# A change to a kernel

A Trainium2 kernel in raw Bass. Each change is traced through the code before it is run; then its result is given, and at the end why.

## The inputs

From the reference program:

~~~python
D_MODEL = 1024
BATCH = 1
SEQ = 512
DEPTH = 1
CONV_WIDTH = D_MODEL // 2
CONV_KERNEL = 31
N_HEADS = 8
HEAD_DIM = 64
ATT_WIDTH = N_HEADS * HEAD_DIM
N_BRANCH = 2
D_FF = -(-8 * D_MODEL // (3 * 256)) * 256
IN_COLS = 2 * CONV_WIDTH + 3 * ATT_WIDTH + N_BRANCH * D_MODEL
Q_BLOCK = 128
EPS = 1e-6
RET_HEADS = 8
RET_HEAD_DIM = 64
RET_WIDTH = RET_HEADS * RET_HEAD_DIM
RET_CHUNK = 128
MLA_HEADS = 8
MLA_NOPE_DIM = 64
MLA_ROPE_DIM = 32
MLA_V_DIM = 64
MLA_Q_RANK = 256
MLA_KV_RANK = 128
MLA_WIDTH = MLA_HEADS * MLA_V_DIM
MIX_WIDTH = RET_WIDTH + MLA_WIDTH
IN_WIDTH = 4 * RET_WIDTH + MLA_Q_RANK + MLA_KV_RANK + MLA_ROPE_DIM
D_FF_2 = 2816
CONV_WIDTH_2 = 3
ROPE_BASE = 10000.0
_drawn_inputs = setup_inputs
def setup_inputs(seed=0):
    out = dict(first_inputs(seed))
    for name, value in second_inputs(seed + 1).items():
        if name != "x":
            out[name + "_2"] = value
    return out
def setup_inputs(seed=0):
    import zlib
    import numpy as np
    out = dict(_drawn_inputs(seed))
    spreads = {}
    factors = {'pre_mix_g': 3.869,
     'post_mix_g': 3.693,
     'pre_ffn_g': 3.872,
     'post_ffn_g': 5.016,
     'conv_b': 4.258,
     'conv_ln_g': 6.907,
     'conv_ln_b': 7.653,
     'attn_norm_w_2': 3.933,
     'ret_gn_w_2': 8.0,
     'mla_q_norm_w_2': 8.0,
     'mla_kv_norm_w_2': 8.0,
     'ffn_norm_w_2': 13.995,
     'conv_b_2': 27.351,
     'final_norm_w_2': 8.355}
    for name, (base, spread) in spreads.items():
        noise = np.random.default_rng([zlib.crc32(name.encode()), seed]).standard_normal(out[name].shape)
        drawn = base * np.exp(spread * noise) if base else spread * noise
        out[name] = __import__('jax').numpy.asarray(drawn.astype(out[name].dtype))
    for name, factor in factors.items():
        out[name] = (out[name] * factor).astype(out[name].dtype)
    return out
~~~

## The kernel

This version passes the check below. Parts that the changes do not touch are left out, as marked.

~~~python
from contextlib import ExitStack
import numpy as np
import concourse.bass as bass
from concourse import mybir
F32 = mybir.dt.float32
F32R = mybir.dt.float32r
I32 = mybir.dt.int32
ACT = mybir.ActivationFunctionType
ALU = mybir.AluOpType
AX = mybir.AxisListType
P = 128
S = 512
# ... lines 13 to 17 left out
PAIRS = HEADS // 2
# ... lines 19 to 25 left out
STAGES = [
# ... lines 27 to 30 left out
    ("up_v", 2, 1), ("up_q", 4, 2), ("up_k", 2, 1), ("mix_out2", 4, 8),
# ... lines 32 to 67 left out
class Stage:
    def __init__(self, name, groups, chunks, first):
        self.name, self.n, self.kc, self.g0, self.next = name, groups, chunks, first, None
# ... lines 71 to 83 left out
def build(nc, dram, out):
    st = plan()
# ... lines 86 to 92 left out
    h_hi, h_lo = (fixed(f"h_{p}", [P, DC, S], F32R) for p in ("hi", "lo"))
# ... lines 94 to 128 left out
    h_f = [at(f"h_f{s}", 86.5 + 2 * s, [P, S]) for s in range(2)]
# ... lines 130 to 161 left out
    names = """in_const in_mats in_round in_vec in_x0 in_x1 in_lag in_pos ada_f0 ada_f1 ada_f2 ada_f3 ada_f4 ada_f5 ada_f6 ada_f7 ada_a0 ada_a1 raw_full0 raw_full1
        rounded c_act ada0_prod ada0_tree shift0_sum ada0_step scale0_sum mod0_cols mod0_done gain_first pads gain_done
        w_hi_done w_lo_done tile_done group_free
        sq_done sum_done stat_done ms_done rs_done tn_done hf_done made_hi made_lo upd_step x_even x_odd
# ... lines 166 to 176 left out
    with ExitStack() as ctx:
        sem = {n: ctx.enter_context(nc.semaphore(n)) for n in names}
# ... lines 179 to 200 left out
        def _(sp):
            sp.dma_start(small[:, :], dram["small"]).then_inc(sem["in_const"], 16)
            sp.dma_start(vec[:, :], dram["vec"]).then_inc(sem["in_vec"], 16)
            def load(stage, k, slot):
                g = stage.g0 + k
# ... lines 206 to 249 left out
            sp.wait_ge(sem["made_lo"], MADE["attn2"])
# ... lines 251 to 255 left out
            for name in ["ret_qk", "ret_val", "latent", "ret_gate", "up_v", "up_q", "up_k", "mix_out2",
# ... lines 257 to 263 left out
        def _(pe):
# ... lines 265 to 297 left out
                    last.then_inc(sem["tile_done"], 1)
# ... lines 299 to 309 left out
                            last.then_inc(sem["tile_done"], 1)
            def weights(g):
                pe.wait_ge(sem["w_lo_done"], g + 1)
                if positive(g - 1):
                    pe.wait_ge(sem["group_free"], g - 1)
# ... lines 315 to 318 left out
            def gemm(stage, x_hi, x_lo, k0=0, rows=False, ready=None, ada=0, per=0, steps=None, beside=None):
                def group(i, s, first=False):
                    for r in range(per):
                        mod_column(ada + (2 * i + s) * per + r, r if per > 1 else s)
                    weights(stage.g0 + 2 * i + s)
# ... lines 324 to 369 left out
            def first_products(g, k):
                if k == 0:
                    weights(g)
                if g == 0:
                    pe.wait_ge(sem["made_lo"], MADE["pre_mix"] + k + 1)
                for t in range(2):
                    for n, (w, xv) in enumerate(((w_hi, h_hi), (w_lo, h_hi), (w_hi, h_lo))):
# ... lines 377 to 379 left out
                        last.then_inc(sem["tile_done"], 1)
# ... lines 381 to 398 left out
            gemm(st["glu"], h_hi, h_lo, ada=0, per=1, steps=(1, 2))
            gemm(st["qk"], h_hi, h_lo, ada=4, per=2)
            gemm(st["val"], h_hi, h_lo, rows=True, ada=12, per=2)
            def head(i, s):
# ... lines 403 to 408 left out
                weights(st["gate"].g0 + n)
                tile(st["gate"], s, 0, h_hi, h_lo)
                tile(st["gate"], s, 1, h_hi, h_lo, passes=range(1))
# ... lines 412 to 421 left out
                tile(st["gate"], s, 1, h_hi, h_lo, passes=range(1, PASSES))
# ... lines 423 to 436 left out
            gemm(st["att_out"], h_hi, h_lo, k0=4, ready=("osp_lo", 0, 0), steps=(0, 1))
            stat_sum("conv_ln")
            gemm(st["att_out"], h_hi, h_lo, k0=4, steps=(1, 2))
            gemm(st["conv_out"], h_hi, h_lo, ready=("made_lo", MADE["conv"], 0))
# ... lines 441 to 443 left out
            for r, n in enumerate(FFN_PARTS):
                gemm(st[f"ffn_in{r}"], h_hi, h_lo, ready=("made_lo", MADE["pre_ffn"], 0) if r == 0 else None)
                gemm(st[f"ffn_out{r}"], mid_hi, mid_lo, ready=("mid_lo_done", 8 + PART_AT[r], 0))
            stat_sum("post_ffn")
            weights(st["ret_qk"].g0)
            first_group(st["ret_qk"], h_hi, h_lo, 0, ("made_lo", MADE["attn2"], 0))
            weights(st["ret_qk"].g0 + 1)
            tile(st["ret_qk"], 1, 0, h_hi, h_lo, passes=range(1))
            stat_sum("attn2")
            tile(st["ret_qk"], 1, 0, h_hi, h_lo, passes=range(1, PASSES))
            tile(st["ret_qk"], 1, 1, h_hi, h_lo)
            gemm(st["ret_qk"], h_hi, h_lo, steps=(1, 2))
            gemm(st["ret_val"], h_hi, h_lo, rows=True)
            for i, (stage, k) in enumerate(((st["latent"], 0), (st["latent"], 1), (st["ret_gate"], 0), (st["ret_gate"], 1))):
                for s in range(2):
                    rows, n = slice(HD * s, HD * s + HD), 2 * i + s
                    if s == 0:
                        pe.wait_ge(sem["qk_lo"], 2 * PAIRS + 2 * i + 2)
                    if n == 0:
                        pe.wait_ge(sem["ms_done"], 6)
                    scores(z, rows, rows, 0, 1, stage_hi, stage_lo, False).then_inc(sem["rz_done"], 1)
                    if s == 0:
                        weights(stage.g0 + k)
                    tile(stage, k, s, h_hi, h_lo)
                    if s == 0:
                        pe.wait_ge(sem["v_lo"], PAIRS + i + 1)
                    if n:
                        pe.wait_ge(sem["ro_evac"], n)
                    pe.wait_ge(sem["rp_lo"], n + 1)
                    values(o_ps, stage_hi, stage_lo, 2, t_hi, t_lo).then_inc(sem["ro_done"], 1)
            pe.wait_ge(sem["ro_evac"], HEADS)
            stat_chunks("c_kv")
            stat_chunks("c_q", z[:, 0:S])
            gemm(st["up_v"], lat_hi, lat_lo, k0=2, rows=True, ready=("made_lo", MADE["lat"], 0))
            for k in range(PAIRS):
                c = PAIRS - 1 - k
                if k:
                    pe.wait_ge(sem["ms_done"], 8 + k)
                mm(o_ps, block_mean[:, :], rqk[:, c, :], start=True, stop=True).then_inc(sem["gn_mean"], 1)
                weights(st["up_q"].g0 + k)
                if k == 0:
                    for c in range(2):
                        pe.wait_ge(sem["made_lo"], MADE["lat"] + 1 + c + 1)
                tile(st["up_q"], k % 2, 0, lat_hi, lat_lo)
                pe.wait_ge(sem["gn_sq"], k + 1)
# ... lines 489 to 495 stand in the diff
                    pe.wait_ge(sem["mtl"], 2 * i + s - 1)
                for t in range(QB):
                    a, w = ROW_AT[t], ROW_W[t]
                    for n, (qq, kk) in enumerate(((m_hi, m_hi), (m_hi, m_lo), (m_lo, m_hi))):
                        mm(z2[s][:, a:a + w], qq[0:96, s, t * P:(t + 1) * P], kk[0:96, 2 + s, 0:w],
                           start=(n == 0), stop=(n == 2), skip_group_check=True)
                    last = mm(z2[s][:, a + w - P:a + w], ident_r, mask_qk_r, start=False, stop=True, skip_group_check=True)
                last.then_inc(sem["mz_done"], 1)
            def mla_transpose(i, s):
                pe.wait_ge(sem["pn_done"], 2 * i + s + 1)
                for kb in range(QB):
                    for t in range(kb, QB):
                        a = BLOCK_AT[kb] + (t - kb) * P
                        last = nc.tensor.transpose(z2[s][:, a:a + P], mp[s][:, ROW_AT[t] + kb * P:ROW_AT[t] + (kb + 1) * P],
                                                   ident[:, :])
                last.then_inc(sem["mt_done"], 1)
            def mla_values(i, s):
                if s == 0:
                    pe.wait_ge(sem["mv_lo"], i + 1)
                pe.wait_ge(sem["mtl"], 2 * i + s + 1)
                values(o2[s], m_hi, m_lo, 4, r_hi[s], mt_lo[s]).then_inc(sem["mo_done"], 1)
            def mla_period(i):
                mla_scores(i, 0)
                mla_transpose(i - 1, 1)
                mla_values(i - 1, 0)
                mla_scores(i, 1)
                mla_transpose(i, 0)
# ... lines 523 to 528 stand in the diff
                mla_period(i)
            mla_transpose(PAIRS - 1, 1)
            mla_values(PAIRS - 1, 0)
            mla_values(PAIRS - 1, 1)
            pe.wait_ge(sem["mo_evac"], HEADS)
            pe.wait_ge(sem["made_lo"], MADE["gn"] + PAIRS)
            gemm(st["mix_out2"], h_hi, h_lo, ready=("mos_lo", 0, PAIRS))
            for r, n in enumerate(FFN_PARTS):
                if r == 0:
                    gemm(st["up0"], xg_hi, xg_lo, ready=("made_lo", MADE["ffn2"], 0), beside=lambda: stat_sum("ffn2"))
                else:
                    gemm(st[f"up{r}"], xg_hi, xg_lo)
                gemm(st[f"down{r}"], mid_hi, mid_lo, ready=("mid_lo_done", 8 + FC + PART_AT[r], 0))
            stat_sum("final")
        @block.scalar
        def _(act):
            A = nc.scalar.activation
            hf = [0]
            norms = [0]
            def apart(n):
                A(spare[:, n:n + 1], small[:, 0:1], ACT.Copy)
            def split_hi(stage, k, slot, half):
                g = stage.g0 + k
                act.wait_ge(raw_full[slot], 16 * (stage.g0 // 2 + half + 1))
                if positive(g - 1):
                    act.wait_ge(sem["tile_done"], 2 * g - 2)
                A(w_hi[slot][:, 0:stage.kc, :], raw[slot][:, 0:stage.kc, :], ACT.Copy).then_inc(sem["w_hi_done"], 1)
            def run(stage, evac, early=False):
                def step(i, s, final=False):
                    def ahead():
                        if early:
                            if not final:
                                split_hi(stage, 2 * i + s + 2, s, i + 1)
                            elif s == 0:
                                split_hi(stage.next, 0, 0, 0)
                        elif not (final and s):
                            split_hi(stage, 2 * i + s + 1, 1 - s, i + s)
                        elif stage.next:
                            split_hi(stage.next, 0, 0, 0)
                        return final
                    evac(i, s, 2 * i + s, ahead)
                n = stage.n // 2
                if n == 2:
                    step(0, 0)
                    step(0, 1)
                elif n > 2:
                    with act.Fori(0, n - 1) as i:
                        step(i, 0)
                        step(i, 1)
                step(n - 1, 0, True)
                step(n - 1, 1, True)
            def arrived(stage, k, t):
                act.wait_ge(sem["tile_done"], 2 * (stage.g0 + k) + t + 1)
            def free(stage, k, ins_of):
                if positive(stage.g0 + k):
                    act.wait_ge(sem["group_free"], stage.g0 + k)
                ins_of().then_inc(sem["group_free"], 1)
# ... lines 586 to 607 left out
            def made(m, dst, shift=None, func=None):
                src = t_n[m % 2]
                act.wait_ge(sem["tn_done"], normed(m))
                if func is not None:
                    if m >= 2:
                        act.wait_ge(sem["made_lo"], m - 1)
                    A(h_f[m % 2][:, :], src[:, :], func, bias=shift).then_inc(sem["hf_done"], 1)
                    hf[0] += 1
                    act.wait_ge(sem["hf_done"], hf[0])
                    src, shift = h_f[m % 2], None
                if shift is None:
                    A(dst, src[:, :], ACT.Copy).then_inc(sem["made_hi"], 1)
                else:
                    A(dst, src[:, :], ACT.Identity, bias=shift).then_inc(sem["made_hi"], 1)
# ... lines 622 to 639 left out
            for c in range(DC):
# ... lines 641 to 647 left out
                made(MADE["pre_mix"] + c, h_hi[:, c, :], mod[:, c:c + 1])
            act.wait_ge(sem["in_round"], 16)
            A(rounded[:, :, :], const_raw[:, :, :], ACT.Copy).then_inc(sem["rounded"], 1)
            def glu(i, s, k, ahead):
# ... lines 652 to 655 left out
                arrived(st["glu"], k, 1)
                if positive(k - 1):
                    act.wait_ge(sem["group_free"], k - 1)
                A(glu_sig[s][:, :], bank[2 * s + 1], ACT.Sigmoid).then_inc(sem["sig_done"], 1)
            def qk(i, s, k, ahead):
                ahead()
                arrived(st["qk"], k, 0)
                A(qkT[:, 2 * k, :], bank[2 * s], ACT.Copy)
                arrived(st["qk"], k, 1)
                free(st["qk"], k, lambda: A(qkT[:, 2 * k + 1, :], bank[2 * s + 1], ACT.Copy))
            def rows_of(stage, dst):
                def evac(i, s, k, ahead):
                    ahead()
                    cols = slice(256 * k, 256 * k + 256)
                    arrived(stage, k, 0)
                    A(dst[:, 0:2, cols], bank[2 * s].rearrange("p (b n) -> p b n", b=2), ACT.Copy)
                    arrived(stage, k, 1)
                    free(stage, k, lambda: A(dst[:, 2:4, cols], bank[2 * s + 1].rearrange("p (b n) -> p b n", b=2), ACT.Copy))
                return evac
            run(st["glu"], glu)
            run(st["qk"], qk)
            run(st["val"], rows_of(st["val"], v_rows))
# ... lines 678 to 682 left out
            def head(i, s, n, ahead):
                rows, g = slice(HD * s, HD * s + HD), st["gate"].g0 + n
# ... lines 685 to 695 left out
                arrived(st["gate"], n, 0)
# ... lines 697 to 705 left out
                arrived(st["gate"], n, 1)
# ... lines 707 to 711 left out
            act.wait_ge(sem["group_free"], st["gate"].g0)
            stage_qk(0, qkT, qkT)
            run(st["gate"], head)
            act.wait_ge(sem["o_evac"], HEADS)
            for c in range(4):
                A(h_hi[:, 4 + c, :], qkT[:, c, :], ACT.Copy).then_inc(sem["osp_hi"], 1)
            act.wait_ge(sem["mean_ps"], 1)
            A(mean[:, :], o_ps, ACT.Copy, scale=1.0 / (4 * P)).then_inc(sem["mean_done"], 1)
            def att_out(i, s, k, ahead):
                if k < 3:
                    ahead()
                if k == 0:
                    act.wait_ge(sem["group_free"], st["att_out"].g0)
# ... lines 725 to 730 left out
                else:
                    for c in range(4):
                        made(MADE["conv"] + c, h_hi[:, c, :], col("conv_ln_b", c), ACT.Silu)
                    ahead()
                    A(gates[:, 0:DC, :], gates[:, 0:DC, :], ACT.Sigmoid).then_inc(sem["gate_sig"], 1)
            run(st["att_out"], att_out)
# ... lines 737 to 742 left out
            def to_y(stage, norm=None):
                def evac(i, s, k, ahead):
                    ahead()
                    for t in range(2):
                        n = 2 * k + t
                        arrived(stage, k, t)
# ... lines 749 to 756 left out
            def squares_after(stage, norm, of):
                def evac(i, s, k, ahead):
                    ahead()
                    act.wait_ge(sem["group_free"], stage.g0 + k + 1)
                    squares(norm, of, lambda c: None, [2 * k, 2 * k + 1])
                return evac
            run(st["conv_out"], merged)
            run(st["mix_out"], to_y(st["mix_out"], "post_mix"))
# ... lines 765 to 770 left out
            for c in range(DC):
                made(MADE["pre_ffn"] + c, h_hi[:, c, :], mod[:, 3 * DC + c:3 * DC + c + 1])
            def gated(stage):
                def evac(i, s, k, ahead):
                    ahead()
                    arrived(stage, k, 0)
                    act.wait_ge(sem["group_free"], stage.g0 + k - 1)
                    A(act_a[s][:, :], bank[2 * s], ACT.Silu).then_inc(sem["mid_silu"], 1)
                    act.wait_ge(sem["group_free"], stage.g0 + k + 1)
# ... lines 780 to 782 left out
            for r in range(3):
                run(st[f"ffn_in{r}"], gated(st[f"ffn_in{r}"]))
# ... lines 785 to 788 left out
                run(st[f"ffn_out{r}"], (to_y(st["ffn_out0"]), lambda i, s, k, ahead: ahead(),
                                        squares_after(st["ffn_out2"], "post_ffn", lambda c: y[:, c, :]))[r])
            norm_rstd("post_ffn", D)
            for c in range(DC):
                squares("attn2", lambda c: x[:, c, :], x_chunk(DC // 2), [c])
                A(h_hi[:, c, :], x[:, c, :], ACT.Copy, scale=col("attn_norm_w_2", c)).then_inc(sem["made_hi"], 1)
            def rotary(i, s, k, ahead):
# ... lines 796 to 798 left out
                for t in range(2):
                    arrived(st["ret_qk"], k, t)
# ... lines 801 to 805 left out
            run(st["ret_qk"], rotary)
            def values_by_rs(i, s, k, ahead):
# ... lines 808 to 810 left out
                for b in range(QB):
                    if b % 2 == 0:
                        arrived(st["ret_val"], k, b // 2)
# ... lines 814 to 819 left out
            run(st["ret_val"], values_by_rs)
# ... lines 821 to 844 left out
            def ret_gate(k, t):
                if t:
                    act.wait_ge(sem["group_free"], st["ret_gate"].g0 + k + 1)
# ... lines 848 to 852 left out
            act.wait_ge(sem["group_free"], st["latent"].g0)
# ... lines 854 to 857 left out
                decays(n)
            run(st["latent"], ret_pair(st["latent"], 0, None))
            run(st["ret_gate"], ret_pair(st["ret_gate"], 2, ret_gate))
            act.wait_ge(sem["lat_done"], 2)
            squares("c_kv", lambda c: lat[:, 2, :], lambda c: None)
            squares("c_q", lambda c: lat[:, c, :], lambda c: None)
            norm_rstd("c_kv", P, load=False)
            act.wait_ge(sem["rs_done"], norms[0])
            norm_rstd("c_q", 2 * P, load=False, dst=rs_q, src=z[:, 0:S])
            made(MADE["lat"], lat_hi[:, 2, :])
            split_hi(st["up_v"], 1, 1, 0)
            for c in range(2):
                made(MADE["lat"] + 1 + c, lat_hi[:, c, :])
            up_v = rows_of(st["up_v"], mv_rows)
            up_v(0, 0, 0, lambda: None)
            up_v(0, 1, 1, lambda: split_hi(st["up_q"], 0, 0, 0))
            def keys(i, s, k, ahead):
                ahead()
                for t in range(2):
                    arrived(st["up_k"], k, t)
                    A(mk[0:HD, 2 * (2 * k + t), :], bank[2 * s + t][0:HD, :], ACT.Copy)
                    odd = lambda: A(mk[0:HD, 2 * (2 * k + t) + 1, :], bank[2 * s + t][HD:P, :], ACT.Copy)
                    if t == 0:
                        odd()
                    else:
                        free(st["up_k"], k, odd)
            def queries(i, s, k, ahead):
                m, c = MADE["gn"] + k, PAIRS - 1 - k
                ahead()
                act.wait_ge(sem["gn_xc"], k + 1)
                A(sq[k % 2][:, :], rqk[:, c, :], ACT.Square).then_inc(sem["gn_sq"], 1)
                if k:
                    act.wait_ge(sem["tn_done"], normed(m - 1))
                rstd(1.0, lambda: act.wait_ge(sem["gn_var"], k + 1), load=False)
                if k == PAIRS - 1:
                    split_hi(st["up_k"], 1, 1, 0)
                def high():
                    act.wait_ge(sem["gn_y"], k + 1)
                    A(h_hi[:, c, :], h_f[m % 2][:, :], ACT.Copy).then_inc(sem["made_hi"], 1)
                if k < PAIRS - 1:
                    high()
                else:
                    act.wait_ge(sem["tn_done"], normed(m))
# ... lines 901 to 913 stand in the diff
                A(m_hi[0:HD, 2 + s, :], chunk(mk, 2 * i + s, slice(0, HD)), ACT.Copy).then_inc(sem["mqk_hi"], 1)
            def mla_v(i):
                A(pair_v(m_hi[:, 4, :]), mv_rows[:, :, bass.ds(P * i, P)], ACT.Copy).then_inc(sem["mv_hi"], 1)
            def mla_exp(i, s):
                act.wait_ge(sem["nmx_done"], 2 * i + s + 1)
                for t in range(QB):
                    a, w = ROW_AT[t], ROW_W[t]
                    last = A(mp[s][:, a:a + w], z2[s][:, a:a + w], ACT.Exp, scale=MLA_SCALE, bias=row_stat[:, s, 4 + t:5 + t],
                             accum_out=row_stat[:, s, 8 + t:9 + t])
                last.then_inc(sem["mp_done"], 1)
            def mla_high(i, s):
                act.wait_ge(sem["mt_done"], 2 * i + s + 1)
                A(r_hi[s][:, :], z2[s][:, 0:ZW], ACT.Copy).then_inc(sem["mth"], 1)
            def mla_out(i, s):
                rows = slice(HD * s, HD * s + HD)
                act.wait_ge(sem["mo_done"], 2 * i + s + 1)
                apart(s)
                A(chunk(mq, 2 * i, rows), o2[s][rows, :], ACT.Copy).then_inc(sem["mo_evac"], 1)
            def mla_period(i, first=False, final=False):
                if not first:
                    mla_high(i - 1, 1)
                mla_exp(i, 0)
                if not final:
                    mla_qk(i + 1, 0)
                if not first:
                    mla_out(i - 1, 0)
                mla_high(i, 0)
                mla_exp(i, 1)
                if not final:
                    mla_qk(i + 1, 1)
# ... lines 944 to 952 stand in the diff
                mla_period(i)
            mla_period(PAIRS - 1, final=True)
            mla_high(PAIRS - 1, 1)
            mla_out(PAIRS - 1, 0)
            mla_out(PAIRS - 1, 1)
            act.wait_ge(sem["mo_evac"], HEADS)
            for c in range(4):
                A(h_hi[:, 4 + c, :], mq[:, 2 * c, :], ACT.Copy).then_inc(sem["mos_hi"], 1)
            def squares_and_high(i, s, k, ahead):
                squares_after(st["mix_out2"], "ffn2", lambda c: x[:, c, :])(i, s, k, ahead)
                for c in (2 * k, 2 * k + 1):
                    A(xg_hi[:, c, :], x[:, c, :], ACT.Copy, scale=col("ffn_norm_w_2", c)).then_inc(sem["made_hi"], 1)
            run(st["mix_out2"], squares_and_high)
            split_hi(st["up0"], 1, 1, 0)
            norm_rstd("ffn2", D)
            def conv_gated(stage, part):
                def evac(i, s, k, ahead):
                    c0 = PART_AT[part] + k
                    chan = c0
                    act.wait_ge(sem["mid_f"], DC + c0 - 1)
                    for t, buf in ((0, up_a[s]), (1, up_b[s])):
                        if t == 0:
                            act.wait_ge(sem["up_raw"], c0 + 1)
                        else:
                            act.wait_ge(sem["group_free"], stage.g0 + k + 1)
                        A(buf[:, :], up_raw[t][s][:, :], ACT.Identity, scale=col("conv_w_2", 2 * 2 * FC + t * FC + chan),
                          bias=col("conv_b_2", t * FC + chan)).then_inc(sem["ident_done"], 1)
                    act.wait_ge(sem["silu_arg"], c0 + 1)
                    A(up_a[s][:, :], up_a[s][:, :], ACT.Silu).then_inc(sem["mid_silu"], 1)
                    ahead()
                    act.wait_ge(sem["mid_f"], DC + c0 + 1)
                    A(chunk(mid_hi, k), up_p[s][:, :], ACT.Copy
                      ).then_inc(sem["mid_hi_done"], 1)
                return evac
            for r in range(3):
                if r:
                    split_hi(st[f"up{r}"], 1, 1, 0)
                run(st[f"up{r}"], conv_gated(st[f"up{r}"], r), early=True)
                run(st[f"down{r}"], squares_after(st["down2"], "final", lambda c: x[:, c, :]) if r == 2
                    else (lambda i, s, k, ahead: ahead()))
            norm_rstd("final", D)
        @block.vector
        def _(dve):
            tt, ts, stt = nc.vector.tensor_tensor, nc.vector.tensor_scalar, nc.vector.scalar_tensor_tensor
            taps = [0]
            def less(out_lo, full, high):
                return tt(out_lo, full, high.bitcast(F32), ALU.subtract)
            def split_lo(stage, k, slot):
                dve.wait_ge(sem["w_hi_done"], stage.g0 + k + 1)
                less(w_lo[slot][:, 0:stage.kc, :], raw[slot][:, 0:stage.kc, :], w_hi[slot][:, 0:stage.kc, :]
                     ).then_inc(sem["w_lo_done"], 1)
            def run(stage, evac, early=False):
                def step(i, s, final=False):
                    def ahead():
                        if early:
                            if not final:
                                split_lo(stage, 2 * i + s + 2, s)
                            elif s == 0:
                                split_lo(stage.next, 0, 0)
                        elif not (final and s):
                            split_lo(stage, 2 * i + s + 1, 1 - s)
                        elif stage.next:
                            split_lo(stage.next, 0, 0)
                        return final
                    evac(i, s, 2 * i + s, ahead)
                n = stage.n // 2
                if n == 2:
                    step(0, 0)
                    step(0, 1)
                elif n > 2:
                    with dve.Fori(0, n - 1) as i:
                        step(i, 0)
                        step(i, 1)
                step(n - 1, 0, True)
                step(n - 1, 1, True)
            def arrived(stage, k, t):
                dve.wait_ge(sem["tile_done"], 2 * (stage.g0 + k) + t + 1)
            def free(stage, k, ins_of):
                if positive(stage.g0 + k):
                    dve.wait_ge(sem["group_free"], stage.g0 + k)
                ins_of().then_inc(sem["group_free"], 1)
            def freed(stage, k):
                dve.wait_ge(sem["group_free"], stage.g0 + k + 1)
            def normalised(m, src, g, by=rs):
                stt(t_n[m % 2][:, :], src, g, by[:, :], ALU.mult, ALU.mult).then_inc(sem["tn_done"], 1)
            def made(m0, n, src, g, dst_hi, dst_lo, shift=None, silu=False, by=rs):
                for c in range(n + 1):
                    if c < n:
                        if c >= 2:
                            dve.wait_ge(sem["made_lo"], m0 + c - 1)
                        normalised(m0 + c, src(c), g(c), by)
                    if c:
                        m = m0 + c - 1
                        dve.wait_ge(sem["made_hi"], m + 1)
                        full = (h_f if silu else t_n)[m % 2]
                        if shift:
                            last = stt(dst_lo[:, c - 1, :], full[:, :], shift(c - 1), dst_hi[:, c - 1, :].bitcast(F32), ALU.add, ALU.subtract)
                        else:
                            last = less(dst_lo[:, c - 1, :], full[:, :], dst_hi[:, c - 1, :])
                        last.then_inc(sem["made_lo"], 1)
# ... lines 1053 to 1072 left out
            def norm(c):
                if c >= 2:
                    dve.wait_ge(sem["made_lo"], c - 1)
                normalised(c, x[:, c, :], gain[:, 0, c:c + 1])
            def low(c):
                dve.wait_ge(sem["made_hi"], c + 1)
                stt(h_lo[:, c, :], t_n[c % 2][:, :], mod[:, c:c + 1], h_hi[:, c, :].bitcast(F32), ALU.add, ALU.subtract
                    ).then_inc(sem["made_lo"], 1)
# ... lines 1081 to 1093 left out
            low(0)
            norm(2)
            low(1)
            scale_sums(4)
            norm(3)
            low(2)
            scale_sums(5)
            low(3)
# ... lines 1102 to 1104 left out
            low(4)
            norm(5)
            split_lo(st["glu"], 1, 1)
            low(5)
# ... lines 1109 to 1112 left out
            low(6)
            modulate(7)
            norm(7)
            low(7)
            def glu(i, s, k, ahead):
# ... lines 1118 to 1122 left out
                arrived(st["glu"], k, 0)
# ... lines 1124 to 1148 left out
            run(st["glu"], glu)
            dve.wait_ge(sem["pads"], 1)
            dve.wait_ge(sem["group_free"], st["qk"].g0)
            run(st["qk"], conv_beside(0))
            run(st["val"], conv_beside(4))
            def stage_qk(i, before, q, k):
# ... lines 1155 to 1158 left out
                less(stage_lo[:, 1, :], chunk(k, PAIRS + i), stage_hi[:, 1, :]).then_inc(sem["qk_lo"], 1)
            def stage_v(i, before, v):
                dve.wait_ge(sem["v_hi"], before + i + 1)
                less(pair_v(stage_lo[:, 2, :]), v[:, :, bass.ds(P * i, P)], pair_v(stage_hi[:, 2, :])).then_inc(sem["v_lo"], 1)
            def head(i, s, n, ahead):
# ... lines 1164 to 1175 left out
                for j, (a, b) in enumerate(HALVES):
                    dve.wait_ge(sem["sph_done"], 2 * n + j + 1)
                    less(t_lo[:, a:b], zbuf[:, a:b], t_hi[:, a:b]).then_inc(sem["spl_done"], 1)
# ... lines 1179 to 1181 left out
                for j, (a, b) in enumerate(HALVES):
                    dve.wait_ge(sem["ah_done"], 2 * n + j + 1)
                    less(t_lo[:, a:b], zbuf[:, a:b], t_hi[:, a:b]).then_inc(sem["al_done"], 1)
# ... lines 1185 to 1187 left out
            run(st["gate"], head)
            for c in range(PAIRS):
                dve.wait_ge(sem["osp_hi"], c + 1)
                less(h_lo[:, 4 + c, :], qkT[:, c, :], h_hi[:, 4 + c, :]).then_inc(sem["osp_lo"], 1)
# ... lines 1192 to 1196 left out
            def gate_att(i, s, k, ahead):
                if k < 3:
                    ahead()
                else:
                    dve.wait_ge(sem["xc_done"], 4)
                    dve.wait_ge(sem["rs_done"], 2)
                    made(MADE["conv"], 4, convolved, lambda c: col("conv_ln_g", c), h_hi, h_lo, silu=True)
                    ahead()
                dve.wait_ge(sem["gate_sig"], 1)
                arrived(st["att_out"], k, 0)
                tt(gates[:, DC + 2 * k, :], gates[:, DC + 2 * k, :], bank[2 * s], ALU.mult)
                arrived(st["att_out"], k, 1)
                free(st["att_out"], k, lambda: tt(gates[:, DC + 2 * k + 1, :], gates[:, DC + 2 * k + 1, :], bank[2 * s + 1], ALU.mult))
            run(st["att_out"], gate_att)
# ... lines 1211 to 1216 left out
            def merged(i, s, k, ahead):
                ahead()
                dve.wait_ge(sem["gate_sig"], 2)
                for t in range(2):
                    n = 2 * k + t
                    arrived(st["conv_out"], k, t)
# ... lines 1223 to 1230 left out
                for t in range(2):
                    n = 2 * k + t
                    dve.wait_ge(sem["mid_hi_done"], n + 1)
                    less(mid_lo[:, n, :], gates[:, n, :], mid_hi[:, n, :]).then_inc(sem["mid_lo_done"], 1)
            def add_normed(first, g, low=None):
                for c in range(DC + 1):
# ... lines 1237 to 1240 left out
                    if c % 2:
                        dve.wait_ge(sem["upd_step"], first + c)
                        tt(x[:, c - 1, :], x[:, c - 1, :], t_n[0][:, :], ALU.add).then_inc(sem["x_even"], 1)
                        if low and c > 1:
                            low(c - 3)
                            low(c - 2)
                dve.wait_ge(sem["x_even"], first // 2 + DC // 2)
                dve.wait_ge(sem["x_odd"], first // 2 + DC // 2)
            run(st["conv_out"], merged)
            run(st["mix_out"], lambda i, s, k, ahead: ahead())
# ... lines 1251 to 1254 left out
            made(MADE["pre_ffn"], DC, lambda c: x[:, c, :], lambda c: gain[:, 2, c:c + 1], h_hi, h_lo,
                 lambda c: mod[:, 3 * DC + c:3 * DC + c + 1])
            def mid_low(m, k, product):
                dve.wait_ge(sem["mid_hi_done"], m + 1)
                less(chunk(mid_lo, k), product[:, :], chunk(mid_hi, k)).then_inc(sem["mid_lo_done"], 1)
            def gated(stage, part):
                def evac(i, s, k, ahead):
                    ahead()
                    dve.wait_ge(sem["mid_silu"], PART_AT[part] + k + 1)
                    arrived(stage, k, 1)
# ... lines 1265 to 1267 left out
            def add_to(dst, stage):
                def evac(i, s, k, ahead):
                    ahead()
                    arrived(stage, k, 0)
                    tt(dst[:, 2 * k, :], dst[:, 2 * k, :], bank[2 * s], ALU.add)
                    arrived(stage, k, 1)
                    free(stage, k, lambda: tt(dst[:, 2 * k + 1, :], dst[:, 2 * k + 1, :], bank[2 * s + 1], ALU.add))
                return evac
            for r in range(3):
                run(st[f"ffn_in{r}"], gated(st[f"ffn_in{r}"], r))
                run(st[f"ffn_out{r}"], add_to(y, st[f"ffn_out{r}"]) if r else (lambda i, s, k, ahead: ahead()))
            dve.wait_ge(sem["rs_done"], 5)
            def gained_low(name, gains, dst_hi, dst_lo):
                def low(c):
                    dve.wait_ge(sem["made_hi"], MADE[name] + c + 1)
                    stt(dst_lo[:, c, :], x[:, c, :], col(gains, c), dst_hi[:, c, :].bitcast(F32), ALU.mult, ALU.subtract
                        ).then_inc(sem["made_lo"], 1)
                return low
            attn2_low = gained_low("attn2", "attn_norm_w_2", h_hi, h_lo)
# ... lines 1287 to 1318 left out
            run(st["ret_qk"], rotary)
            dve.wait_ge(sem["rs_diag"], 1)
            nc.vector.reduce_sum(rs_col, pair_v(t_n[0][:, :]), AX.X).then_inc(sem["rs_col"], 1)
            run(st["ret_val"], only_ahead)
            def key_rope():
                ps = bank[2 * 1 + 1]
                arrived(st["latent"], 1, 1)
# ... lines 1326 to 1332 left out
            def beside(n):
# ... lines 1334 to 1336 left out
                arrived(stage, k, t)
# ... lines 1338 to 1343 left out
            def ret_pair(i0):
                def evac(_, slot, k, ahead):
                    i = i0 + k
                    for s in range(2):
# ... lines 1348 to 1359 left out
                        less(t_lo[:, :], rp[:, :], t_hi[:, :]).then_inc(sem["rp_lo"], 1)
# ... lines 1361 to 1365 left out
                return evac
            dve.wait_ge(sem["rp_done"], 2 * PAIRS)
            stage_qk(0, PAIRS, rqk, rqk)
            run(st["latent"], ret_pair(0))
            run(st["ret_gate"], ret_pair(2))
            dve.wait_ge(sem["rs_done"], 7)
            made(MADE["lat"], 1, lambda c: lat[:, 2, :], lambda c: col("mla_kv_norm_w_2"), lat_hi[:, 2:3], lat_lo[:, 2:3])
            split_lo(st["up_v"], 1, 1)
            dve.wait_ge(sem["rs_done"], 8)
            dve.wait_ge(sem["made_lo"], MADE["lat"] + 1)
            made(MADE["lat"] + 1, 2, lambda c: lat[:, c, :], lambda c: col("mla_q_norm_w_2", c), lat_hi, lat_lo, by=rs_q)
            split_lo(st["up_q"], 0, 0)
            dve.wait_ge(sem["ro_evac"], HEADS)
            def rotate(k):
                c, s = PAIRS - 1 - k, k % 2
                for t in range(2):
                    h = 2 * k + t
                    dve.wait_ge(sem["mq_done"], h + 1)
                    if h:
                        dve.wait_ge(sem["qrope_done"], h)
                    tt(rope_t[0][64:96, :], bank[2 * s + t][64:96, :], cos_mla[64:96, :], ALU.mult).then_inc(sem["rope_m"], 1)
                    turn = lambda: tt(rope_t[1][64:96, :], bank[2 * s + t][96:128, :], sin_mla[96:128, :], ALU.mult)
                    if t == 0:
                        turn().then_inc(sem["rope_s"], 1)
                        dve.wait_ge(sem["rope_s"], 2 * PAIRS + k + 1)
                    else:
                        free(st["up_q"], k, turn)
                        freed(st["up_q"], k)
                    dve.wait_ge(sem["rope_m"], 1 + PAIRS + h + 1)
                    tt(mq[64:96, 2 * c + t, :], rope_t[0][64:96, :], rope_t[1][64:96, :], ALU.add).then_inc(sem["qrope_done"], 1)
            def queries(i, s, k, ahead):
                m, c = MADE["gn"] + k, PAIRS - 1 - k
                dve.wait_ge(sem["gn_mean"], k + 1)
                tt(rqk[:, c, :], rqk[:, c, :], o_ps, ALU.subtract).then_inc(sem["gn_xc"], 1)
                ahead()
                if k:
                    rotate(k - 1)
                dve.wait_ge(sem["gn_xc"], k + 1)
                dve.wait_ge(sem["rs_done"], 8 + k + 1)
                normalised(m, rqk[:, c, :], col("ret_gn_w_2", c))
                if k == PAIRS - 1:
                    split_lo(st["up_k"], 1, 1)
# ... lines 1408 to 1416 stand in the diff
                less(m_lo[0:96, s, :], chunk(mq, 2 * i + s, slice(0, 96)), m_hi[0:96, s, :]).then_inc(sem["mqk_lo"], 1)
                dve.wait_ge(sem["mqk_hi"], 4 * i + 2 * s + 2)
                less(m_lo[0:HD, 2 + s, :], chunk(mk, 2 * i + s, slice(0, HD)), m_hi[0:HD, 2 + s, :]).then_inc(sem["mqk_lo"], 1)
            def mla_v(i):
                dve.wait_ge(sem["mv_hi"], i + 1)
                less(pair_v(m_lo[:, 4, :]), mv_rows[:, :, bass.ds(P * i, P)], pair_v(m_hi[:, 4, :])).then_inc(sem["mv_lo"], 1)
            def mla_max(i, s):
                n = 2 * i + s
                dve.wait_ge(sem["mz_done"], n + 1)
                for t in range(QB):
                    a, w = ROW_AT[t], ROW_W[t]
                    last = nc.vector.reduce_max(row_stat[:, s, t:t + 1], z2[s][:, a:a + w], AX.X)
                last.then_inc(sem["mx_done"], 1)
                dve.wait_ge(sem["mx_done"], n + 1)
                ts(row_stat[:, s, 4:8], row_stat[:, s, 0:4], -MLA_SCALE, None, ALU.mult).then_inc(sem["nmx_done"], 1)
            def mla_norm(i, s):
                n = 2 * i + s
                dve.wait_ge(sem["mp_done"], n + 1)
                nc.vector.reciprocal(row_stat[:, s, 12:16], row_stat[:, s, 8:12]).then_inc(sem["rcp_done"], 1)
                dve.wait_ge(sem["rcp_done"], n + 1)
                for t in range(QB):
                    a, w = ROW_AT[t], ROW_W[t]
                    last = ts(mp[s][:, a:a + w], mp[s][:, a:a + w], row_stat[:, s, 12 + t:13 + t], None, ALU.mult)
                last.then_inc(sem["pn_done"], 1)
            def mla_low(i, s):
                dve.wait_ge(sem["mth"], 2 * i + s + 1)
                less(mt_lo[s][:, :], z2[s][:, 0:ZW], r_hi[s][:, :]).then_inc(sem["mtl"], 1)
            def mla_period(i, first=False, final=False):
                mla_max(i, 0)
                if not first:
                    mla_low(i - 1, 1)
                mla_norm(i, 0)
                if not final:
                    mla_qk(i + 1, 0)
                mla_max(i, 1)
                mla_low(i, 0)
                mla_norm(i, 1)
                if not final:
                    mla_qk(i + 1, 1)
                mla_v(i)
            for s in range(2):
# ... lines 1458 to 1463 stand in the diff
                mla_period(i)
            mla_period(PAIRS - 1, final=True)
            mla_low(PAIRS - 1, 1)
            for c in range(PAIRS):
                dve.wait_ge(sem["mos_hi"], c + 1)
                less(h_lo[:, 4 + c, :], mq[:, 2 * c, :], h_hi[:, 4 + c, :]).then_inc(sem["mos_lo"], 1)
            ffn2_low = gained_low("ffn2", "ffn_norm_w_2", xg_hi, xg_lo)
            def add_and_split(i, s, k, ahead):
                add_to(x, st["mix_out2"])(i, s, k, ahead)
                for c in (2 * k, 2 * k + 1):
                    ffn2_low(c)
            run(st["mix_out2"], add_and_split)
            split_lo(st["up0"], 1, 1)
            dve.wait_ge(sem["rs_done"], 13)
            def conv_gated(stage, part):
                def evac(i, s, k, ahead):
                    c0 = PART_AT[part] + k
                    for t in range(2):
                        arrived(stage, k, t)
                        by_rs = lambda: tt(up_raw[t][s][:, :], bank[2 * s + t], rs[:, :], ALU.mult)
                        if t == 0:
                            by_rs().then_inc(sem["up_raw"], 1)
                        else:
                            free(stage, k, by_rs)
                    for t, buf in ((0, up_a[s]), (1, up_b[s])):
                        tap = lambda back: stt(buf[:, back:], up_raw[t][s][:, 0:S - back],
                                               col("conv_w_2", ((2 - back) * 2 + t) * FC + c0), buf[:, back:], ALU.mult, ALU.add)
                        dve.wait_ge(sem["ident_done"], 2 * c0 + t + 1)
                        tap(1).then_inc(sem["conv2"], 1)
                        dve.wait_ge(sem["conv2"], 2 * c0 + t + 1)
                        tap(2).then_inc(sem["silu_arg" if t == 0 else "up_arg"], 1)
                    dve.wait_ge(sem["up_arg"], c0 + 1)
                    dve.wait_ge(sem["mid_silu"], FC + c0 + 1)
                    tt(up_p[s][:, :], up_a[s][:, :], up_b[s][:, :], ALU.mult).then_inc(sem["mid_f"], 1)
                    ahead()
                    mid_low(DC + FC + c0, k, up_p[s])
                return evac
            for r in range(3):
                if r:
                    split_lo(st[f"up{r}"], 1, 1)
                run(st[f"up{r}"], conv_gated(st[f"up{r}"], r), early=True)
                run(st[f"down{r}"], add_to(x, st[f"down{r}"]))
            freed(st["down2"], 3)
# ... lines 1507 to 1600 left out
def stage_weights(a):
# ... lines 1602 to 1607 left out
    out = {"glu": halves(w_in[:, 0:1024], 512, 0, 4), "qk": w_in[:, 1024:2048], "val": w_in[:, 2048:2560], "gate": w_in[:, 2560:],
# ... lines 1609 to 1611 left out
           "up_v": w_ukv[:, :, 64:].reshape(P, -1), "up_k": w_ukv[:, :, :64].reshape(P, -1),
           "up_q": np.concatenate([w_uq, w_uq[:, :, 80:96], w_uq[:, :, 64:80]], axis=2).reshape(256, PAIRS, -1)[:, ::-1].reshape(256, -1), "mix_out2": a["w_out_2"][0]}
# ... lines 1614 to 1640 left out
~~~

## The check

Each version is built for the chip and then run in the instruction-level simulator with its race detector on. The run must end, and the outputs must be finite and agree with the reference within bounds. A version can fail by a data race, a semaphore race, a deadlock, NaN or inf, wrong values, a read of memory that it has not written, or a refusal by the build. The simulator fills memory that was never written with NaN and refuses most reads of bytes that still belong to an earlier tile. The race detector takes semaphore waits and drains, with what follows from them, as order. Queue order serves between TensorE's matmuls and transposes, except in the row-tile case below; on another engine it does not order a compute instruction's write after an earlier compute instruction's read, whatever the distance. It also counts as data races, when nothing orders them, two engines on one PSUM bank and 32-partition quadrant, reads included; two matmuls from different row tiles of one tiling mode into one bank and quadrant; and two Pool instructions in which different Q7 cores both read or both write the same 16 partitions, the cores being counted from each operand's start partition. A wait on an engine's compute instruction covers its earlier compute instructions. Most reads of SBUF or PSUM bytes last written under another tensor's name are refused, padding included.

## Change 1, to the kernel above

~~~diff
--- before.py
+++ after.py
@@ -489,7 +489,6 @@
                 mm(o_ps, block_mean[:, :], sq[k % 2][:, :], start=True, stop=True).then_inc(sem["gn_var"], 1)
                 tile(st["up_q"], k % 2, 1, lat_hi, lat_lo)
             gemm(st["up_k"], lat_hi, lat_lo, k0=2)
-            pe.wait_ge(sem["group_free"], st["mix_out2"].g0)
             def mla_scores(i, s):
                 pe.wait_ge(sem["mqk_lo"], 4 * i + 2 * s + 2)
                 if positive(2 * i + s - 1):
@@ -523,6 +522,8 @@
                 mla_values(i - 1, 1)
             for s in range(2):
                 pe.wait_ge(sem["kst_lo"], s + 1)
+                if s:
+                    pe.wait_ge(sem["group_free"], st["mix_out2"].g0)
                 mla_scores(0, s)
             mla_transpose(0, 0)
             with pe.Fori(1, PAIRS) as i:
@@ -901,13 +902,11 @@
                 for t in range(2):
                     arrived(st["up_q"], k, t)
                     A(mq[0:HD, 2 * c + t, :], bank[2 * s + t][0:HD, :], ACT.Copy).then_inc(sem["mq_done"], 1)
-                if k == PAIRS - 1:
-                    high()
-            run(st["up_q"], queries)
-            for k in range(2):
-                keys(0, k, k, lambda: None)
+                return high
+            last_high = []
+            run(st["up_q"], lambda i, s, k, ahead: last_high.append(queries(i, s, k, ahead)))
+            keys(0, 0, 0, lambda: None)
             act.wait_ge(sem["kpe_done"], 1)
-            act.wait_ge(sem["group_free"], st["mix_out2"].g0)
             act.wait_ge(sem["qrope_done"], HEADS)
             def mla_qk(i, s):
                 A(m_hi[0:96, s, :], chunk(mq, 2 * i + s, slice(0, 96)), ACT.Copy).then_inc(sem["mqk_hi"], 1)
@@ -944,9 +943,13 @@
                 if not first:
                     mla_out(i - 1, 1)
                 mla_v(i)
+            arrived(st["up_k"], 1, 1)
             for s in range(2):
                 A(m_hi[64:96, 2 + s, :], kpe[64:96, :], ACT.Copy).then_inc(sem["kst_hi"], 1)
                 mla_qk(0, s)
+                if s == 0:
+                    keys(0, 1, 1, lambda: None)
+                    last_high[-1]()
             mla_period(0, first=True)
             split_hi(st["mix_out2"], 0, 0, 0)
             with act.Fori(1, PAIRS - 1) as i:
@@ -1408,9 +1411,14 @@
                     rotate(k)
                 dve.wait_ge(sem["tn_done"], normed(m))
                 tt(h_f[m % 2][:, :], t_n[m % 2][:, :], rgate[:, c, :], ALU.mult).then_inc(sem["gn_y"], 1)
-                dve.wait_ge(sem["made_hi"], m + 1)
-                less(h_lo[:, c, :], h_f[m % 2][:, :], h_hi[:, c, :]).then_inc(sem["made_lo"], 1)
-            run(st["up_q"], queries)
+                def low():
+                    dve.wait_ge(sem["made_hi"], m + 1)
+                    less(h_lo[:, c, :], h_f[m % 2][:, :], h_hi[:, c, :]).then_inc(sem["made_lo"], 1)
+                if k < PAIRS - 1:
+                    low()
+                return low
+            last_low = []
+            run(st["up_q"], lambda i, s, k, ahead: last_low.append(queries(i, s, k, ahead)))
             dve.wait_ge(sem["qrope_done"], HEADS)
             def mla_qk(i, s):
                 dve.wait_ge(sem["mqk_hi"], 4 * i + 2 * s + 1)
@@ -1458,6 +1466,8 @@
                 dve.wait_ge(sem["kst_hi"], s + 1)
                 less(m_lo[64:96, 2 + s, :], kpe[64:96, :], m_hi[64:96, 2 + s, :]).then_inc(sem["kst_lo"], 1)
                 mla_qk(0, s)
+                if s == 0:
+                    last_low[-1]()
             mla_period(0, first=True)
             split_lo(st["mix_out2"], 0, 0)
             with dve.Fori(1, PAIRS - 1) as i:
~~~

### Trace

**Step 1. Hunks.**
- PE, line 489: the wait `group_free >= st["mix_out2"].g0` ahead of the MLA prologue goes.
- PE, line 523: the same wait returns inside `for s in range(2)`, for s=1 only, before `mla_scores(0, 1)`. It touches z2[0], z2[1] and banks 0-3.
- ACT, line 901: the last `high()` (h_f to h_hi, `made_hi`) becomes a returned closure. `keys` for k=1 leaves this place, and the ACT wait on `group_free` is deleted.
- ACT, line 944: `arrived(st["up_k"], 1, 1)` is added. After `mla_qk(0, 0)` come `keys(0, 1, 1)` and `last_high[-1]()`.
- DVE, lines 1408 and 1458: the last `low()` is deferred to after `mla_qk(0, 0)`.

**Step 2. Do the closures hold the right values?**
up_q has n=4 groups, so `run` takes the `n == 2` branch: Python steps k=0,1,2,3 with no Fori. Each call of `queries` binds its own m and c. `last_high[-1]` and `last_low[-1]` belong to k=3, with m=MADE["gn"]+3 and c=0. For k<3, ACT runs `high()` at once and DVE runs `low()` at once under `if k < PAIRS - 1`. `made_hi` and `made_lo` still rise once per chunk, in order, since no other printed increment of either falls in between. The indices are right.

**Step 3. Can the new order deadlock?**
ACT: keys 0, `kpe_done`, `qrope_done >= 8`, `arrived(up_k,1,1)`, kst copy, `mla_qk(0,0)`, keys 1, high.
DVE: the k=3 query ends with `gn_y`, then come `qrope_done`, `kst_hi >= 1`, `mla_qk(0,0)`, then low on `made_hi`.
PE up_k group 1 needs `w_lo_done`, whose split_lo(up_k,1,1) comes in DVE's k=3 query before `rotate(k)`, and `group_free >= up_k.g0`, which is given by the last up_q free in `rotate(3)`. Nothing there needs keys 1. DVE's low waits on ACT's high, which waits only on `gn_y`, already issued. PE's s=1 wait needs keys 1's free, which ACT reaches without any score. There is no cycle.

**Step 4. PE writes z2[0] before group 1 of up_k is freed. Is a bank still being read?**
`mla_scores(0,0)` waits for `mqk_lo >= 2`. That follows `mqk_hi >= 2`, which ACT raises after `keys(0,0,0)`. A wait on an engine's compute instruction covers its earlier compute instructions, so banks 0 and 1 are released. `keys(0,1,1)` reads `bank[2]` and `bank[3]` afterwards, unordered with these scores. Whether z2[0] lies in bank 2 or 3 depends on the declarations of z2, which are left out. The hunk is safe only if z2[0] avoids both. This stays open and no verdict is built on it. For z2[1], the moved wait covers both groups.

**Step 5. What did the deleted ACT wait order?**
`act.wait_ge(sem["group_free"], st["mix_out2"].g0)` waited on an increment that ACT itself makes in `keys(0,1,1)`. It therefore gave two orders:
- PE has finished reading the up_k operands.
- ACT's own writes of `mk` have completed.

The first is kept by `arrived(st["up_k"], 1, 1)`, i.e. `tile_done >= 2*(up_k.g0+1)+2`. The second needs its own search.

**Step 6. Is the read of mk in `mla_qk(0, 0)` ordered after its write?**
Writer: `keys(0,0,0)` at t=0 issues `A(mk[0:HD, 2 * (2 * k + t), :], ...)`, which is `mk[0:64, 0, :]`, with no increment. At t=1 it writes slots 2 and 3, the last one with `group_free` rising to up_k.g0+1.
Reader: `A(m_hi[0:HD, 2 + s, :], chunk(mk, 2 * i + s, slice(0, HD)))` with i=0, s=0, which reads head 0 of mk, rows 0:64. These are the same bytes.

The ACT waits between writer and reader:
- `arrived(up_k, 0, 1)`: PE's group 0, tile 1. PE's tile does not depend on the copy of tile 0.
- `free(up_k, 0)`: `group_free >= up_k.g0`, which is met by up_q's frees and excludes the one being made.
- `kpe_done >= 1`: DVE's key rope, from the latent stage.
- `qrope_done >= 8`: DVE's rotate(3), which waits on `mq_done`. ACT raised `mq_done` in the queries, before keys.
- `arrived(up_k, 1, 1)`: PE's group 1. `weights(up_k.g0 + 1)` asks only `group_free >= g - 1`, i.e. up_k.g0, so not group 0's free.

None of these follows from the completion of `mk[0:64, 0, :]`. Lines inside `gemm` are left out, but the printed `weights` is what governs group reuse.

**Step 7. Does ACT's queue order supply it?**
The check takes semaphore waits and drains as order, and lets queue order serve between TensorE's matmuls and transposes, except in the row-tile case. The Trainium skill's VectorE page says a same-engine read after write is not safe without a semaphore, and measures a stale ScalarE accumulator output used as the next op's `scale`. It adds that one intervening op removed the staleness in those VectorE cases. Here five ACT instructions lie between (three copies in keys, the kpe copy, the mq copy), so the value would probably be right; the ordering in the detector's sense is still absent. Elsewhere ACT waits on its own increments before rereading: `mo_evac >= HEADS` before copying mq, and `hf_done` before reading h_f. The unordered pair is a data race candidate on every schedule.

**Step 8. The other reads of mk.**
`mla_qk(0,1)` reads slot 1, written by keys 0. It follows `keys(0,1,1)`, whose `free` waits for `group_free >= up_k.g0 + 1`, so it is ordered. Slots 2 and 3 are read in period 0, after `nmx_done`. Slot 2's read follows `nmx_done >= 1`, which leads back through `mz_done`, `mqk_lo` and `mqk_hi` to ACT past keys 0. Slots 4 and up come from keys 1; `mz_done >= 2` lies behind PE's `group_free` wait for s=1. Only slot 0 is exposed.

**Step 9. Longer lives.**
h_f of the last gn chunk now lives past the first writes to m_hi and m_lo. Of these addresses only h_f's is printed, so an overlap cannot be tested. `h_hi[:, 0, :]` and `h_lo[:, 0, :]` are consumed by mix_out2 behind `made_lo >= MADE["gn"] + PAIRS`, which still covers the late low. Operands are unchanged in engine and memory.

**Step 10. Weighing.**
The firmest finding is step 6: deleting ACT's own `group_free` wait and moving `keys(0,1,1)`, whose `free` waits for `group_free >= up_k.g0 + 1`, behind `mla_qk(0, 0)` leaves the read of `mk[0:64, 0, :]` in `mla_qk(0, 0)` ordered after its write by queue position only. The open bank placement of step 4 would also show as a data race. Deadlock and wrong indices are closed. The forecast is that the race detector will report ACT against ACT on mk. The doubt is whether it accepts ScalarE queue order for a read after a write at this distance.

Verdict before the run: it fails with a data race (chance of passing: 27 in 100).

### Result

The version failed with a data race.

~~~text
RaceCondition: Single-core race (core 0)
READ(mk_146) without proper synchronization with prior op WRITE(mk_146) which is Activation instruction #557, but this READ is only synchronized with Activation instructions through #556.
Prior Instruction I-7078 : ACT Activation wait:S[tile_done]>=161 out=[dt.float32@mk_146_set:[[4096, 64], [1, 512]]] in=[dt.float32@psum_set:[[4096, 64], [1, 512]], 0, 1, 0] func=ActivationFunctionType.Copy 
Current Instruction I-7089 : ACT Activation out=[dt.float32r@m_hi_149_set+1024:[[2560, 64], [1, 512]]] in=[dt.float32@mk_146_set:[[4096, 64], [1, 512]], 0, 1, 0] func=ActivationFunctionType.Copy  update:S[mqk_hi]++1
~~~

## Trying a fix

Step 6 found this. `tile_done>=161` marks #557 as the copy into `mk[0:HD, 0, :]` in `keys(0,0,0)`; I-7089 rereads it for `m_hi`, covered only through #556. In the passing kernel the wait for `group_free >= up_k.g0 + 1` in `keys(0,1,1)`, which now runs after the reread, ordered them, and so did the deleted ACT `group_free` wait. A wait for group 0's free restores that and leaves keys 1 deferred.

~~~diff
--- before.py
+++ after.py
@@ -945,4 +945,5 @@
                 mla_v(i)
             arrived(st["up_k"], 1, 1)
+            act.wait_ge(sem["group_free"], st["up_k"].g0 + 1)
             for s in range(2):
                 A(m_hi[64:96, 2 + s, :], kpe[64:96, :], ACT.Copy).then_inc(sem["kst_hi"], 1)
~~~

The count `up_k.g0 + 1` is reached by the last copy of `keys(0,0,0)`, so slots 0 to 3 of `mk` are complete before any reread. The increment is already issued, so no deadlock arises, and the next one comes after the wait. Left open are the bank placement of `z2[0]` against `bank[2]` and `bank[3]`, and a possible overlap of `h_f` with `m_hi` or `m_lo`. Neither is printed, yet the intended schedule suggests both are clear. Chance of passing: 76 in 100.

The patched version failed with a data race.

~~~text
RaceCondition: Single-core race (core 0)
WRITE(mk_146) without proper synchronization with prior op READ(rgate_129) which is DVE instruction #678, but this WRITE is only synchronized with DVE instructions through #677.
Prior Instruction I-9454 : DVE TensorTensor wait:S[tn_done]>=27 out=[dt.float32@h_f0_94_set:[[512, 128], [1, 512]]] in=[dt.float32@t_n0_92_set:[[512, 128], [1, 512]], dt.float32@rgate_129_set:[[2048, 128], [1, 512]]] op=AluOpType.mult  update:S[gn_y]++1
Current Instruction I-7092 : ACT Activation wait:S[tile_done]>=163 out=[dt.float32@mk_146_set+2048:[[4096, 64], [1, 512]]] in=[dt.float32@psum_set+1024:[[4096, 64], [1, 512]], 0, 1, 0] func=ActivationFunctionType.Copy 
~~~

### A second try, on top of the first

The `mk[0:HD, 0, :]` fault is gone; one it hid shows. I-9454 is DVE's k=3 product reading `rgate[:, 0, :]` and raising `gn_y` to 4. I-7092, `tile_done>=163`, is the `keys(0,1,1)` copy into slot 4 (offset 2048 = 4 * 512), which shares those bytes. Before the change `high()` waited for `gn_y >= 4` ahead of `keys`; now `last_high[-1]()` follows `keys(0,1,1)`. ACT's `qrope_done >= 8` covers `rotate(3)`, which precedes the product, hence only #677. A repair needs `gn_y >= PAIRS` before keys 1. Placed ahead of the `kst_hi` copy, it also orders the product before the first `m_hi` writes and, through `kst_hi`, DVE's `m_lo` writes, which formerly followed `made_hi`. The copy of `high()` stays deferred.

~~~diff
--- before.py
+++ after.py
@@ -946,4 +946,5 @@
             arrived(st["up_k"], 1, 1)
             act.wait_ge(sem["group_free"], st["up_k"].g0 + 1)
+            act.wait_ge(sem["gn_y"], PAIRS)
             for s in range(2):
                 A(m_hi[64:96, 2 + s, :], kpe[64:96, :], ACT.Copy).then_inc(sem["kst_hi"], 1)
~~~

DVE raises `gn_y` once per query, so `PAIRS` is reached by the k=3 product, before DVE waits for `kst_hi`; no deadlock or later increment arises. All `rgate` reads then precede slots 4 to 7. Since the original never ordered DVE's last `h_f` read before `m_hi` or `mk` writes, those buffers should be disjoint. The remaining risk is `z2[0]` sharing `bank[2]` or `bank[3]`, or another alias in left-out declarations. Chance of passing: 82 in 100.

The patched version passed the check.

The pass bears out the two added waits together; nothing was run on a chip. The `gn_y` wait cures the second fault but stands earlier than `keys(0, 1, 1)` needs, so the `kst_hi` and `mla_qk(0, 0)` copies now wait for DVE's last product too. "never ordered DVE's last `h_f` read before `m_hi`" holds for the prologue: later `m_hi` copies follow `nmx_done`, behind that read.

## Why change 1 failed

First rule, from the check: ACT's queue order does not stand in for a semaphore between a write and a later read. The passing kernel was protected by `keys(0, 1, 1)` running before `mla_qk(0, 0)`: its `free` waits for `group_free >= 81`, which is enough for slots 0 to 3 of `mk`; ACT's wait for `group_free >= st["mix_out2"].g0`, i.e. 82, after both `keys` calls, covered them again.

The VectorE page measures stale same-engine reads between consecutive ops. Here five ACT copies lie between the write and the read, so for the first fault likely only the checker objects; that was not run.

Second rule: a wait at the head of a moved block also orders what follows the block. The `gn_y` wait in `high()` kept every `rgate` read ahead of the first `mk` write; once `keys(0, 1, 1)` ran before the last `high()`, slot 4 had no such order. That pair lies on two engines, so no queue orders it at all, and the Trainium skill's overview calls unsynchronised access to the same memory a real hazard.

The trace in hindsight. Step 6 decided the first fault and holds: none of the ACT waits that it lists covers `mk[0:64, 0, :]`. Step 10's doubt, whether the race detector accepts ScalarE queue order at this distance, is settled: it does not.

Step 8 searched the reads of `mk` only. Step 9 weighed longer lives, but for `h_f`, and did not ask what the `gn_y` wait inside `high()` had ordered for the `keys` copies behind it; there lay the second fault.

Steps 4 and 9 rested on left-out declarations and said so. The patched version still lets `mla_scores(0, 0)` run beside `keys(0, 1, 1)`, and still runs the last high and low after `mla_qk(0, 0)`. Its pass speaks against a bank clash with `bank[2]` and `bank[3]` and against an overlap of `h_f` with the first `m_hi` or `m_lo` writes.

To carry over. When a wait on an engine's own increment is deleted or moved, search for that engine's later reads of its own earlier writes, and test whether any remaining wait implies that those writes completed; a wait on another engine's progress often does not. When a block that contains a wait is moved later, search also what the overtaking instructions write, including bytes shared under another tensor's name.
